# A change to a kernel

A Trainium2 kernel in raw Bass. Each change is traced through the code before it is run; then its result is given, and at the end why.

## The inputs

From the reference program:

~~~python
D_MODEL = 1024
BATCH = 1
SEQ = 256
DEPTH = 2
N_MIXERS = 2
GRID_W = 64
S5_WIDTH = D_MODEL // 2
S5_GROUP = 16
S5_STATE = 64
S5_GROUPS = S5_WIDTH // S5_GROUP
DT_MIN = 1e-3
DT_MAX = 1e-1
N_HEADS = 16
HEAD_DIM = D_MODEL // N_HEADS
WIN_ROWS_MAX = 8
WIN_COLS = 16
Q_COL_BLOCK = 16
COL_BAND = Q_COL_BLOCK + WIN_COLS
N_COL_BLOCKS = GRID_W // Q_COL_BLOCK
N_GROUPS = 4
EXPERTS_PER_GROUP = 8
TOP_K_IN_GROUP = 2
EXPERT_FF = D_MODEL // 4
PLE_DIM = 256
N_S5_LAYERS = (DEPTH + 1) // 2
N_NAT_LAYERS = DEPTH // 2
RMS_EPS = 1e-6
MASK_VALUE = -1e30
kernel_name = "hybrid_s5_natten_hmoe_encoder"
~~~

The reference program's inputs, by name, type and shape:

~~~text
x: float32 [1, 256, 1024]
p: float32 [2, 1, 256, 256]
norm_mix: float32 [2, 1024]
norm_ffn: float32 [2, 1024]
norm_ple: float32 [2, 1024]
s5_w_in: float32 [1, 1024, 512]
s5_lam_re: float32 [1, 2, 32, 64]
s5_lam_im: float32 [1, 2, 32, 64]
s5_log_dt: float32 [1, 2, 32]
s5_b_re: float32 [1, 2, 32, 64, 16]
s5_b_im: float32 [1, 2, 32, 64, 16]
s5_c_re: float32 [1, 2, 32, 16, 64]
s5_c_im: float32 [1, 2, 32, 16, 64]
s5_d: float32 [1, 512]
s5_w_out: float32 [1, 512, 2048]
nat_w_qkv: float32 [1, 1024, 3072]
nat_q_norm: float32 [1, 64]
nat_k_norm: float32 [1, 64]
nat_rpb: float32 [1, 16, 15, 31]
nat_w_o: float32 [1, 1024, 1024]
moe_w_group: float32 [2, 1024, 4]
moe_b_group: float32 [2, 4]
moe_w_expert: float32 [2, 1024, 32]
moe_b_expert: float32 [2, 32]
moe_w_gate: float32 [2, 4, 8, 1024, 256]
moe_w_up: float32 [2, 4, 8, 1024, 256]
moe_w_down: float32 [2, 4, 8, 256, 1024]
ple_w_proj: float32 [2, 256, 1024]
ple_w_gate: float32 [2, 1024, 1024]
~~~

## The kernel

This version passes the check below. Parts that the changes do not touch are left out, as marked.

~~~python
import math
from contextlib import ExitStack
import concourse.bass as bass
from concourse import mybir
F32 = mybir.dt.float32
F32R = mybir.dt.float32r
U32 = mybir.dt.uint32
I32 = mybir.dt.int32
ALU = mybir.AluOpType
ACT = mybir.ActivationFunctionType
AX = mybir.AxisListType
P = 128
# ... lines 13 to 17 left out
SG, SH, SP_ = 32, 16, 64
SW = SG * SH
L = 8
NC_ = T // L
NH, HD, GW, ROWS = 16, 64, 64, 4
# ... lines 23 to 37 left out
MAGIC = 12582912.0
TWO_PI_HI = 6.28125
TWO_PI_LO = 2 * math.pi - 6.28125
TURN = 6.2831850
def bc(ap, axis, n):
    dims = [list(d) for d in ap.ap]
    dims.insert(axis, [0, n])
    return bass.AP(ap.tensor, ap.offset, dims)
def program(nc, I, out):
    ctx = ExitStack()
    with ctx:
        sems = {}
        def S(name):
            if name not in sems:
                sems[name] = ctx.enter_context(nc.semaphore(name))
            return sems[name]
        base = 16512
        addr = [base]
        def at(name, shape, dtype, off):
            return nc.alloc_sbuf_tensor_at(name, shape, dtype, offset=off)
        def new(name, shape, dtype=F32):
            n = 4
            for s in shape[1:]:
                n *= s
            n = (n + 31) // 32 * 32
            t = at(name, shape, dtype, addr[0])
            addr[0] += n
            return t
        ident = new("ident", [P, P])
        tri = new("tri", [P, P], F32R)
        mhalf = new("mhalf", [P, 32])
        ones = new("ones", [P, P], F32R)
        iota_i = at("iota_i", [P, NE], I32, base + 160000)
        row_i = at("row_i", [P, 1], I32, base + 160256)
        iota_e = new("iota_e", [P, NE])
        iota_g = new("iota_g", [P, NE])
        row64 = new("row64", [P, 1])
        gT = new("gT", [P, 6, KD])
        begin_i = new("begin_i", [P, NE], I32)
        tal = new("tal", [P, 2, NE])
        bounds = new("bounds", [P, 2, NP])
        col = new("col", [P, NP])
        wcol = new("wcol", [P, NP])
        ss = new("ss", [P, 4])
        ms = new("ms", [P, 4])
        rstd = new("rstd", [P, 4])
        slot = new("slot", [P, TT, 2])
        frstd = new("frstd", [P, TT])
        fms = new("fms", [P, TT])
# ... lines 87 to 92 stand in the diff
        A_H = A0 + 8192
        hhi = at("hhi", [P, TT, KD, P], F32R, A_H)
        hlo = at("hlo", [P, TT, KD, P], F32R, A_H + 8192)
        A_XG = A_H + 16384
        xg = at("xg", [P, KD, 2 * T], F32, A_XG)
        hf = at("hf", [P, TT, KD, P], F32, A_XG + 8192)
        hsq = at("hsq", [P, TT, D], F32, A_H)
        hT = at("hT", [P, KD, T], F32, A_XG)
        A_HI = A_XG + 32768
        A_O = A_HI + 32768
        ohi = at("ohi", [P, D], F32R, A_H)
        olo = at("olo", [P, D], F32R, A_H + 4096)
        xe = at("xe", [P, 4, KD, CAP], F32, A_O)
        iota_s = at("iota_s", [P, 2 * T], F32, A_O + 4096)
        iota_si = at("iota_si", [P, 2 * T], I32, A_O + 6144)
        diag = at("diag", [P, 2, 2, TT, P], F32, A_O + 4096)
        h = at("h", [P, TT, D], F32, A_O)
        A_S = A_O + 8192
        sel = at("sel", [P, TT, 2 * T], F32R, A_S)
        wrow = at("wrow", [P, 2 * T], F32, A_S)
        wjunk = at("wjunk", [P, 2 * T], F32, A_S + 2048)
        selT = at("selT", [P, 2, T], F32R, A_S + 4096)
        A_W = A_S + 2048 + 4096
        act = at("act", [P, 2, 2, P], F32, A_W)
        actT = at("actT", [P, 2, P], F32, A_W + 2048)
        srow = at("srow", [P, 2 * T], F32, A_W + 3072)
        A_R = A_W + 5632
        RS = 6144
        assert A_R + 4 * RS * 4 <= 229368
        ring = [at(f"ring{s}", [P, RS], F32, A_R + s * RS * 4) for s in range(4)]
        ring += [at(f"ring{4 + s}", [P, RS], F32, A_XG + 16384 + s * RS * 4) for s in range(2)]
        S_OV = 5
        PS = ctx.enter_context(nc.psum_tensor("PS", [P, 8, 512], F32))
        ubias = nc.dram_tensor("ubias", (NH, ROWS * UDC * ROWS), F32, kind="Internal").ap()
        ud = nc.dram_tensor("ud", (SW, T), F32, kind="Internal").ap()
        def kp(w, k):
            return w.rearrange("(p k) n -> p k n", k=k)
        items = []
        def item(s, *parts):
            items.append((s, parts))
            return len(items) - 1
        IT = {}
        IT["w_in"] = item(0, (0, I["s5_w_in"][0].rearrange("(k p) n -> p k n", p=P)))
        wo_s5 = I["s5_w_out"][0].rearrange("(k p) n -> p k n", p=P)
        IT["w_out"] = [item(0, (0, wo_s5[:, :, 0:D])), item(1, (0, wo_s5[:, :, D:2 * D]))]
        moe_item = []
        def moe_items(i, order_):
            moe_item.append(len(items))
            for e in range(NE):
# ... lines 142 to 187 left out
        def arrived(eng, n):
            eng.wait_ge(loaded[items[n][0]], 80 * nth[n])
        def later_arrived(eng, n):
            eng.wait_ge(later[items[n][0]], 32 * nth_moe[n])
        IN_HALVES = (3, 4, NP - 1)
        def in_halves(n):
            return (n - moe_item[0 if n < moe_item[1] else 1]) // 2 in IN_HALVES
        def down_arrived(eng, n):
            eng.wait_ge(down_loaded[items[n][0]], 16 * nth_moe[n])
        GBANK = (0, 1, 2, 3, 6, 7, 0, 1)
        SEEN = NE + 2
        def blocks(i, e, part):
            return SEEN * i + (2 * part + e + 1 if e < 2 else e + 3)
        V_BANK = (0, 5, 0, 2)
        block = ctx.enter_context(nc.Block())
        GD = (2, 3, 4)
        NI = {0: 0, 2: 1, 3: 2, 5: 3}
        x_part = (S("glu_used"), S("wo_used"))
        O1 = A_R + RS * 4
        A_T = A_R + 2 * RS * 4
        s5W = at("s5W", [P, 2, SG, L, SH], F32, A_XG)
        s5V = at("s5V", [P, 2, SG, L, SH], F32, A_HI)
        s5WT = at("s5WT", [P, SG, 2, P], F32, A_T)
        tmp = [at(f"tmp{n}", [P, SG // 2, L, SH], F32, A_T + 32768 + 8192 * n) for n in range(2)]
        s5T = [at("s5T0", [P, SG, P], F32, A_T + 32768), at("s5T1", [P, SG, P], F32, A_T)]
        s5hT = at("s5hT", [P, KD, T], F32, A_H)
        hsq0 = at("hsq0", [P, TT, D], F32, A_XG)
        uT = at("uT", [P, SW // P, L, NC_], F32, A_H)
        us = at("us", [P, SG, NC_], F32, A_H + 4096)
        vS = at("vS", [P, 8, 2, P], F32, A_O)
        braw = at("braw", [P, SP_, SH], F32, A_H + 8192)
        bbar = at("bbar", [P, 2, SG, SH], F32, A_H + 12288)
        stab = at("stab", [P, SG, NC_], F32, A_H + 8192)
        ctab = at("ctab", [P, SG, NC_], F32, A_W)
        rpt = at("rpt", [NH, 2 * WR - 1, 2 * WC - 1], F32, A_S + 4096)
        ubt = at("ubt", [NH, ROWS, UDC, ROWS], F32, A_S)
        dec = at("dec", [P, SG, NC_], F32, O1 + 16384)
        craw = at("craw", [P, 2, 4, 2, SP_], F32, A_R + 16384)
        cT = at("cT", [P, 2, SG, SH], F32, A_R + 16384 + 4096)
        mask = at("mask", [P, P], F32, A_S + 4096)
        lam = at("lam", [SG, 2, 2, SP_], F32, O1)
        ldt = at("ldt", [SG, 2], F32, O1 + 1024)
        ldtb = at("ldtb", [SG, 2, SP_], F32, O1 + 11264)
        pq = at("pq", [P, 14, SG], F32, O1 + 1056)
        lamT = at("lamT", [P, 2, SG], F32, O1 + 2848)
        dtt = at("dtt", [P, SG], F32, O1 + 3104)
        wp_i = at("wp_i", [P, L], I32, O1 + 3232)
        wp = at("wp", [P, L], F32, O1 + 3264)
        cidx_i = at("cidx_i", [P, NC_], I32, O1 + 3296)
        cidx = at("cidx", [P, NC_], F32, O1 + 3424)
        t32 = at("t32", [P, 3, SG], F32, O1 + 3552)
        quarter = at("quarter", [P, 1], F32, O1 + 3936)
        zrow = at("zrow", [1, P], F32, A_S + 5632)
        pw = at("pw", [P, 7, SG, L], F32, O1 + 4096)
        sc = [at(f"sc{n}", [P, SG, NC_], F32, a_) for n, a_ in
              enumerate((A_R + 16384, A_R + 20480, A_O, A_O + 4096, A_H + 12288, O1 + 20480))]
        ys = at("ys", [P, L, 8, SH], F32, A_XG + 24576)
        yT = [at(f"yT{n}", [P, SW // P, T], F32, A_XG + 4096 * n) for n in range(5)]
        glu = [at(f"glu{n}", [P, 512], F32, A_XG + 20480 + 2048 * n) for n in range(2)]
        RX = A_W
        wr = at("wr", [P, KD, NE + NG], F32, A_W + 4096)
        rbias = at("rbias", [P, NE + NG], F32, A_W + 5248)
        lg = at("lg", [P, TT, 40], F32, RX)
        gmx = at("gmx", [P, TT, 8], F32, RX + 320)
        gix = at("gix", [P, TT, 8], U32, RX + 384)
        emx = at("emx", [P, TT, 8], F32, RX + 448)
        eix = at("eix", [P, TT, 8], U32, RX + 512)
        gf = at("gf", [P, TT], F32, RX + 576)
        eid = at("eid", [P, TT, 2], F32, RX + 608)
        gex = at("gex", [P, TT, NG], F32, RX + 640)
        gsum = at("gsum", [P, TT], F32, RX + 672)
        dlt = at("dlt", [P, TT], F32, RX + 704)
        e21 = at("e21", [P, TT], F32, RX + 736)
        wgt = at("wgt", [P, TT, 2], F32, RX + 768)
        ngm = at("ngm", [P, TT], F32, RX + 800)
        den = at("den", [P, TT], F32, RX + 832)
        most = at("most", [1, 8], F32, RX + 864)
        pen = at("pen", [P, TT, NE], F32, RX + 896)
        ml = at("ml", [P, TT, NE], F32, RX + 1152)
        eq = at("eq", [P, TT, 2, NE], F32, RX + 1408)
        low = at("low", [P, TT, 2, NE], F32, RX + 1920)
        ptmp = at("ptmp", [P, TT, 2, NE], F32, RX + 1920)
        mb = at("mb", [P, TT, 2, NE], F32R, RX + 2432)
        msk, below = mb[:, :, 0], mb[:, :, 1]
        okr = at("okr", [P, 2, NP], F32, RX + 2944)
        qk = at("qk", [P, TT, 2 * NH, HD], F32, A_HI)
        vt = at("vt", [P, TT, D], F32, A_HI + 16384)
        sq = at("sq", [P, 2 * NH, HD], F32, A_XG)
        qss = at("qss", [P, TT, 2 * NH], F32, A_W)
        qms = at("qms", [P, TT, 2 * NH], F32, A_W + 256)
        qrs = at("qrs", [P, TT, 2 * NH], F32, A_W + 512)
        qkw = at("qkw", [P, 2], F32, A_W + 1024)
        qT = at("qT", [P, NH // 2, T], F32, A_XG + 16384)
        kT = at("kT", [P, NH // 2, T], F32, A_XG + 24576)
        oT = at("oT", [P, NH // 2, T], F32, A_O)
        bias = at("bias", [P, NPR, NB_, P], F32, A_H)
        maskb = at("maskb", [P, NB_, BC, ROWS], F32, A_S)
        vb = at("vb", [P, 2, D], F32, A_HI + 24576)
        V_OF = ((vt, 0), (vb, 0), (vb, 1), (vt, 1))
        prob = at("prob", [P, 4, NB_, P], F32, A_XG)
        probT = at("probT", [P, 2, NB_, P], F32, A_XG + 8192)
        qkw8 = at("qkw8", [P, 1], F32, A_W + 1248)
        mx = at("mx", [P, 4, NB_], F32, A_W + 1056)
        rs = at("rs", [P, 4, NB_], F32, A_W + 1120)
# ... lines 292 to 339 left out
            def link(ins):
                n[0] += 1
                ins.then_inc(sem, 1)
                eng.wait_ge(sem, n[0])
            return link
        NB = 4
        def store(eng, n, rows):
            c, t = divmod(n, 2)
            cs = slice(512 * c, 512 * c + 512)
# ... lines 349 to 352 left out
        def _(sp):
# ... lines 354 to 373 left out
            def load_pair(n):
# ... lines 375 to 382 left out
                for half in range(2):
                    sp.wait_ge(S("gu_done" if half else "gu_half"), NP * i + e // 2 - 2)
                    for m in (n, n + 1):
                        s, (gate_, up_, down_) = items[m]
                        cs = slice(1024 * half, 1024 * half + 1024)
# ... lines 388 to 418 left out
            uv = ud.rearrange("(g h) (s c) -> s h g c", h=SH, s=L)
            for s in range(L):
                sp.dma_start(us[SH * s:SH * s + SH, :, :], uv[s]).then_inc(S("u_moved"), 16)
# ... lines 422 to 433 left out
            for i in range(2):
                m0 = moe_item[i]
                for e in range(6):
                    if items[m0 + e][0] == 4:
                        if i == 0:
                            sp.wait_ge(S("x_ready"), 1)
                        else:
                            sp.wait_ge(S("pv_done"), NPR)
                    load_gate_up(m0 + e)
                    load_down(m0 + e, True)
                for p in range(3, NP + 1):
                    if p < NP:
                        load_pair(m0 + 2 * p)
                    if p >= 4:
                        load_down(m0 + 2 * p - 2, False)
                        load_down(m0 + 2 * p - 1, False)
                wviews = [I["moe_w_gate"][i].rearrange("g j (p k) n -> p (g j) (k n)", k=KD),
                          I["moe_w_up"][i].rearrange("g j (p k) n -> p (g j) (k n)", k=KD),
                          I["moe_w_down"][i].rearrange("g j (p k) n -> p (g j) (k n)", k=2)]
                def more(n):
                    sp.wait_ge(S(f"ov_free{i}"), n + 1)
                    e = n % NE
                    for c, w in enumerate(wviews):
                        sp.dma_start(ring[S_OV][:, 2048 * c:2048 * c + 2048],
                                     w[:, bass.ds(e, 1), :].rearrange("p e n -> p (e n)"))\
                            .then_inc(S(f"ov_loaded{i}"), 16)
                for n in (IT["ple"][i][1], IT["ple"][i][0], IT["ple"][i][2]):
                    load(n)
                if i == 0:
                    load(IT["qkv"][0])
                sp.wait_ge(S("d_done"), 2 * NP * (i + 1))
                overflow(sp, i, more, lambda: sp.sem_inc(S(f"ov_free{i}"), 1),
                         lambda: sp.wait_ge(S(f"ov_free{i}"), NOV + 1))
                if i == 0:
                    for n in IT["qkv"][1:] + IT["wo"]:
                        load(n)
            for n in range(4):
                store(sp, n, range(ROWS) if n < 3 else (0, 1))
            sp.wait_ge(S("stored"), 64 * ROWS)
        @block.gpsimd
        def _(pool):
            link = seq(pool, S("pool_own"))
            pool.memset(ident[:, :], 0.0)
            pool.memset(mask[:, :], 1.0)
            pool.memset(tri[:, :].bitcast(F32), 1.0)
            link(pool.memset(ones[:, :].bitcast(F32), 1.0))
            pool.affine_select(out=ident[:, :], in_=ident[:, :], compare_op=ALU.not_equal, fill=1.0, base=0,
                               pattern=[[-1, P]], channel_multiplier=1).then_inc(S("ident_ready"), 1)
            pool.affine_select(out=tri[:, :], in_=tri[:, :], compare_op=ALU.is_gt, fill=0.0, base=0,
# ... lines 483 to 488 stand in the diff
            link(pool.iota(cidx_i[64:P, :], pattern=[[-1, NC_]], base=NC_ - 1, channel_multiplier=0))
            link(pool.iota(iota_i[:, :], pattern=[[1, NE]], base=0, channel_multiplier=0))
            for b in (0, 64):
                link(pool.iota(row_i[b:b + 64, :], pattern=[[1, 1]], base=0, channel_multiplier=1))
            pool.tensor_copy(wp[:, :], wp_i[:, :])
            pool.tensor_copy(cidx[:, :], cidx_i[:, :])
            link(pool.tensor_copy(iota_e[:, :], iota_i[:, :]))
            pool.tensor_copy(row64[:, :], row_i[:, :])
            link(pool.tensor_scalar(iota_g[:, :], iota_e[:, :], 1.0 / EG, -0.5 + 0.5 / EG, ALU.mult, ALU.add))
            link(pool.tensor_scalar(iota_g[:, :], iota_g[:, :], MAGIC, None, ALU.add))
            link(pool.tensor_scalar(iota_g[:, :], iota_g[:, :], MAGIC, None, ALU.subtract))
            link(pool.memset(quarter[:, :], TURN / 4))
            link(pool.memset(zrow[:, :], 0.0))
            pool.memset(mhalf[:, :], -0.5).then_inc(S("consts"), 1)
            def norm_pow(n):
                pool.wait_ge(S("ms_ready"), NI[n] + 1)
                m = slice(2 * (NI[n] % 2), 2 * (NI[n] % 2) + TT)
                pool.tensor_tensor(rstd[:, m], ms[:, m], mhalf[:, 0:TT], ALU.pow).then_inc(S("rstd_ready"), 1)
            def moe(i):
                pool.wait_ge(S("router_loaded"), 64 * (i + 1))
                pool.wait_ge(S("gT_loaded"), 80)
                pool.tensor_tensor(wr[:, :, :], wr[:, :, :], bc(gT[:, i, :], 2, NE + NG), ALU.mult)\
                    .then_inc(S("wr_ready"), 1)
                for t in range(TT):
                    pool.wait_ge(S("fms_ready"), TT * i + t + 1)
                    pool.tensor_tensor(frstd[:, t:t + 1], fms[:, t:t + 1], mhalf[:, 0:1], ALU.pow)\
                        .then_inc(S("frstd_ready"), 1)
                pool.wait_ge(x_part[i], 4)
                link(pool.iota(iota_si[:, :], pattern=[[1, 2 * T]], base=0, channel_multiplier=0))
                pool.tensor_copy(iota_s[:, :], iota_si[:, :]).then_inc(S("wr_ready"), 1)
                for t in range(TT):
                    pool.wait_ge(S("hhi_ready"), TT * i + t + 1)
                    pool.tensor_tensor(hlo[:, t], hf[:, t], hhi[:, t].bitcast(F32), ALU.subtract)\
                        .then_inc(S("hlo_ready"), 1)
                pool.wait_ge(S("begin_ready"), i + 1)
                for part in range(2):
                    pool.wait_ge(S("xg_ready"), KD * i + 4 * part + 4)
                    for e in range(2):
                        first = pool.value_load(begin_i[0:1, e:e + 1], min_val=0, max_val=2 * T - CAP)
                        pool.tensor_copy(xe[:, e, 4 * part:4 * part + 4, :],
                                         xg[:, 4 * part:4 * part + 4, bass.ds(first, CAP)]).then_inc(S("xe_ready"), 1)
                pool.wait_ge(S("row_done"), 2 * i + 2)
                for e in range(2, NE):
                    if e >= 4:
                        pool.wait_ge(S("gu_done"), NP * i + (e - 4) // 2 + 1)
                    first = pool.value_load(begin_i[0:1, e:e + 1], min_val=0, max_val=2 * T - CAP)
                    pool.tensor_copy(xe[:, e % 4, :, :], xg[:, :, bass.ds(first, CAP)]).then_inc(S("xe_ready"), 1)
            pool.wait_ge(S("angle_steps"), 3)
            t8, t8n = t32[:, 0], t32[:, 1]
            ct0, ct1 = sc[5][:, :, :], ctab[:, :, :]
            link(pool.tensor_scalar(t8, pq[:, 2], float(L), None, ALU.mult))
            link(pool.tensor_scalar(t8n, t8, MAGIC, None, ALU.add))
            link(pool.tensor_scalar(t8n, t8n, MAGIC, None, ALU.subtract))
            link(pool.tensor_tensor(t8, t8, t8n, ALU.subtract))
            link(pool.tensor_tensor(ct0, bc(t8, 2, NC_), bc(cidx[:, :], 1, SG), ALU.mult))
            link(pool.tensor_scalar(ct1, ct0, MAGIC, None, ALU.add))
            norm_pow(0)
            pool.wait_ge(S("angle_steps"), 4)
            link(pool.tensor_scalar(ct1, ct1, MAGIC, None, ALU.subtract))
            pool.tensor_tensor(ct0, ct0, ct1, ALU.subtract).then_inc(S("cphase_ready"), 1)
            for n in range(8):
                q, c = divmod(n % 4, 2)
                g0 = slice(16 * q, 16 * q + 16)
                dst = (s5W if n < 4 else s5V)[:, c, g0]
                minus = c == (0 if n < 4 else 1)
                pool.wait_ge(S("prod_ready"), n + 1)
                pool.tensor_tensor(dst, dst, tmp[n % 2][:, :, :, :], ALU.subtract if minus else ALU.add)\
                    .then_inc(S("sum_ready"), 1)
            pool.wait_ge(S("sum_ready"), 8)
            pool.wait_ge(S("dec_ready"), 1)
# ... lines 559 to 570 stand in the diff
            pool.dma_start(rpt[:, :, :], I["nat_rpb"][0]).then_inc(S("table_moved"), 16)
            link(pool.memset(ubt[:, :, :, :], 0.0))
            pool.wait_ge(S("table_moved"), 16)
            for rq in range(ROWS):
                src = rpt[:, WR - 1 - rq:WR - 1 - rq + ROWS, :][:, ::-1, ::-1]
                link(pool.tensor_copy(ubt[:, rq, 16:16 + 2 * WC - 1, :], src.rearrange("p k i -> p i k")))
            pool.dma_start(ubias, ubt[:, :, :, :].rearrange("p q i k -> p (q i k)")).then_inc(S("table_moved"), 16)
            pool.wait_ge(S("table_moved"), 32)
            moe(0)
            norm_pow(2)
            pool.wait_ge(S("x_ready"), 2)
            link(pool.memset(maskb[:, :, :, :], 0.0))
            for b in (0, 64):
                def keep(j0, j1, c0, c1, sign, base_):
                    m = maskb[b:b + 64, j0:j1, c0:c1, :]
                    link(pool.affine_select(out=m, in_=m, compare_op=ALU.is_ge, fill=MASKV,
                                            base=base_ + 4 * sign * c0,
                                            pattern=[[0, j1 - j0], [4 * sign, c1 - c0], [0, ROWS]],
                                            channel_multiplier=-sign))
                keep(0, 1, 0, BC, 1, 4 * WC // 2 + 3)
                keep(0, 1, WC, BC, -1, 4 * (WC // 2 - 1))
                keep(1, 3, 0, BC, 1, 3)
                keep(1, 3, 0, BC, -1, 4 * (WC - 1))
                keep(3, 4, 0, WC, 1, 3 - 4 * WC // 2)
                keep(3, 4, 0, BC, -1, 4 * (WC + WC // 2 - 1))
            norm_pow(3)
            pool.wait_ge(S("x_ready"), 3)
            for j in range(NB_):
                for par in range(2):
                    for rq in range(ROWS):
                        off = par * ROWS * UDC * ROWS + rq * UDC * ROWS + ROWS * (QC * j - BAND[j])
                        src = bass.AP(ubias.tensor, off,
                                      [[ROWS, QC], [2 * ROWS * UDC * ROWS, NPR], [1, P]])
                        pool.dma_start(bias[64 * par + rq:64 * par + 64:ROWS, :, j, :], src)\
                            .then_inc(S("bias_loaded"), 16)
            pool.wait_ge(S("bias_loaded"), 16 * NB_ * 2 * ROWS)
            for a in range(NPR):
                pool.tensor_tensor(bias[:, a], bias[:, a], maskb[:, :, :, :].rearrange("p j c r -> p j (c r)")[:, :, ::-1],
                                   ALU.add).then_inc(S("bias_ready"), 1)
            for t in range(TT):
                pool.wait_ge(S("qms_ready"), t + 1)
                pool.tensor_tensor(qrs[:, t, :], qms[:, t, :], mhalf[:, :], ALU.pow)\
                    .then_inc(S("qrs_ready"), 1)
            pool.wait_ge(S("qkv_a"), 6)
            pool.wait_ge(S("qkv_d"), 6)
            for n, (p0, p1, t, src0) in enumerate(((0, 96, 0, 32), (96, P, 1, 0), (0, 32, 0, 96), (32, P, 1, 0))):
                pool.dma_start(vb[p0:p1, n // 2, :], vt[src0:src0 + p1 - p0, t, :]).then_inc(S("v_moved"), 16)
            moe(1)
            norm_pow(5)
        @block.scalar
        def _(ac):
# ... lines 622 to 633 left out
            def raw_hi(d, kq):
                for t in range(TT):
                    ac.wait_ge(S("raw_T"), 4 * d + 2 * kq + t + 1)
                    ac.activation(rawh[d][:, 4 * kq:4 * kq + 4, P * t:P * t + P],
                                  PS[:, NB + 2 * kq + t, :].rearrange("p (k t) -> p k t", k=4),
                                  ACT.Copy).then_inc(S("rawh_ready"), 1)
            def dense_hi(n, c0, c1):
# ... lines 641 to 643 left out
                for c in range(c0, c1):
# ... lines 645 to 647 left out
                    for k in range(2):
                        ins = ac.activation(dwh[:, c, k], dense_w(n, c)[0][:, k], ACT.Copy,
                                            scale=gT[:, g, 2 * c + k:2 * c + k + 1])
                    ins.then_inc(S("dense_hi"), 1)
            def input_rows():
                ac.wait_ge(S("rstd_ready"), 1)
                for t in range(TT):
                    ac.activation(h[:, t, :], x[:, t, :], ACT.Copy, scale=rstd[:, t:t + 1]).then_inc(S("h_ready"), 1)
            def input_evict():
                ac.wait_ge(S("gain_loaded"), 16)
                for k in range(KD):
                    ac.wait_ge(S("h_T"), k // 2 + 1)
                    ac.activation(s5hT[:, k, :], PS[:, 4 + k // 2, T * (k % 2):T * (k % 2) + T], ACT.Copy,
                                  scale=gT[:, 5, k:k + 1]).then_inc(S("hT_a"), 1)
            perm = lambda ap: ap.rearrange("p (j b) -> p b j", j=4)
            ac.wait_ge(S("s5_T"), 1)
            ac.activation(dtt[:, :].rearrange("p (b j) -> p b j", j=4), perm(PS[:, 5, 0:SG]), ACT.Exp)\
                .then_inc(S("dt_ready"), 1)
            ac.wait_ge(S("angle_steps"), 2)
            ac.activation(pq[:, 6], pq[:, 3], ACT.Sin).then_inc(S("trig_ready"), 1)
            ac.activation(pq[:, 7], pq[:, 4], ACT.Sin).then_inc(S("trig_ready"), 1)
            ac.wait_ge(S("angle_steps"), 3)
            ac.activation(pw[:, 5], pw[:, 1], ACT.Sin, scale=TURN).then_inc(S("powx_ready"), 1)
            ac.activation(pw[:, 6], pw[:, 2], ACT.Sin, scale=TURN).then_inc(S("powx_ready"), 1)
            ac.activation(pq[:, 5], pq[:, 0], ACT.Exp).then_inc(S("trig_ready"), 1)
            ac.activation(pw[:, 3], pw[:, 0], ACT.Exp).then_inc(S("powx_ready"), 1)
            ac.activation(pw[:, 4], pw[:, 0], ACT.Exp, scale=-1.0).then_inc(S("powx_ready"), 1)
            link(ac.activation(t32[:, 2], pq[:, 0], ACT.Exp, scale=float(L)))
            norm_sq()
            input_rows()
            input_evict()
            ac.activation(dec[:, :, :], bc(t32[:, 2], 2, NC_), ACT.Copy).then_inc(S("dec_ready"), 1)
            ac.wait_ge(S("cphase_ready"), 1)
            ac.wait_ge(S("s5_T"), 2)
            ac.activation(stab[:, :, :], sc[5][:, :, :], ACT.Sin, scale=TURN)
            link(ac.activation(ctab[:, :, :], sc[5][:, :, :], ACT.Abs))
            ac.activation(ctab[:, :, :], ctab[:, :, :], ACT.Sin, bias=quarter[:, 0:1], scale=-TURN)\
                .then_inc(S("ctab_ready"), 1)
            ac.wait_ge(S("s5_T"), 3)
            for k in range(4):
                ac.activation(uT[:, k].rearrange("p s (r c) -> p s r c", r=ROWS),
                              PS[:, 4 + k // 2, T * (k % 2):T * (k % 2) + T]
                              .rearrange("p (c s r) -> p s r c", s=L, r=ROWS), ACT.Copy).then_inc(S("uT_part"), 1)
            for c in range(2):
                ac.wait_ge(S("c_T"), c + 1)
                ac.activation(cT[:, c].rearrange("p (b j) h -> p j b h", j=4),
                              PS[:, 6 + c, :].rearrange("p (j b h) -> p j b h", j=4, h=SH), ACT.Copy)\
                    .then_inc(S("cT_ready"), 1)
            def weights_T(n):
                ac.wait_ge(S("W_T"), n + 1)
                ac.activation(s5WT[:, 2 * n:2 * n + 2].rearrange("p g r n -> p (g r n)"), PS[:, 2 + n % 2, :], ACT.Copy)\
                    .then_inc(S("WT_ready"), 1)
            def inputs(m):
                ac.wait_ge(S("v_done"), m + 1)
                ac.activation(vS[:, 2 * m:2 * m + 2].rearrange("p b r n -> p (b r n)"), PS[:, V_BANK[m], :], ACT.Copy)\
                    .then_inc(S("vS_ready"), 1)
            for n in range(10):
                weights_T(n)
            inputs(0)
            inputs(1)
            for n in range(10, 16):
                weights_T(n)
            inputs(2)
# ... lines 711 to 718 stand in the diff
                              PS[:, 6 + k, :].rearrange("c (g s h) -> c g s h", g=4, s=L),
                              ACT.Copy).then_inc(S("ys_part"), 1)
            def gelu_tanh(k):
                ac.wait_ge(S("inner_ready"), k + 1)
                ac.activation(yT[3][:, k, :], yT[2][:, k, :], ACT.Tanh, scale=math.sqrt(2 / math.pi))\
                    .then_inc(S("tanh_ready"), 1)
            y_evict(0)
            y_evict(1)
            for k in range(4):
                gelu_tanh(k)
            def square(i, t):
                ac.wait_ge(x_part[i], 2 * t + 2)
                ac.activation(hsq[:, t, :], x[:, t, :], ACT.Square, accum_out=fss[:, t:t + 1]).then_inc(S("fss_ready"), 1)
            def x_evict(i, t):
                ac.wait_ge(S("x_T"), 2 * (TT * i + t) + 1)
                ac.activation(hT[:, 0:4, P * t:P * t + P], PS[:, 2 * t, :].rearrange("p (k t) -> p k t", k=4),
                              ACT.Copy).then_inc(S("xT_a"), 1)
            def token_split(i, t):
                ac.wait_ge(S("frstd_ready"), TT * i + t + 1)
                link(ac.activation(hf[:, t], x[:, t, :].rearrange("p (a k) -> p k a", k=KD), ACT.Copy,
                                   scale=frstd[:, t:t + 1]))
                ac.activation(hhi[:, t], hf[:, t], ACT.Copy).then_inc(S("hhi_ready"), 1)
            for n in range(4):
                ac.wait_ge(S("glu_done"), n + 1)
                if n >= 2:
                    ac.wait_ge(S("glu_used"), n - 1)
                ac.activation(glu[n % 2][:, :], PS[:, 5 + 2 * (n % 2), :], ACT.Sigmoid).then_inc(S("sig_ready"), 1)
                if n == 1:
                    square(0, 0)
                elif n == 2:
                    x_evict(0, 0)
                    token_split(0, 0)
            def gather_evict(i, k):
                ac.wait_ge(S("gather_done"), KD * i + k + 1)
                ac.activation(xg[:, k, :], PS[:, GBANK[k], :], ACT.Copy, scale=gT[:, i, k:k + 1])\
                    .then_inc(S("xg_ready"), 1)
            def silu(i, p):
                ac.wait_ge(S("gu_done"), NP * i + p + 1)
                if p >= 2:
                    ac.wait_ge(S("act_T"), NP * i + p - 1)
                ac.activation(act[:, p % 2], PS[:, 0, 0:FF].rearrange("p (f k) -> p k f", k=2), ACT.Silu)\
                    .then_inc(S("silu_ready"), 1)
            def out_hi(i, p):
                for n in range(2):
                    ac.wait_ge(S("d_done"), 2 * (NP * i + p) + n + 1)
                    if n == 0 and NP * i + p:
                        ac.wait_ge(S("comb_done"), NP * i + p)
                    ac.activation(ohi[:, 512 * n:512 * n + 512], PS[:, 2 + n, :], ACT.Copy)\
                        .then_inc(S("ohi_ready"), 1)
            def moe(i):
# ... lines 769 to 785 left out
                ac.activation(pT[:, :, :].rearrange("p k t -> p (k t)"), PS[:, 0, :], ACT.Copy).then_inc(S("pT_ready"), 1)
# ... lines 787 to 793 left out
            def ple(i):
# ... lines 795 to 803 left out
                def sigmoid(n):
# ... lines 805 to 812 left out
                    ac.activation(sg[n % 2][:, :], PS[:, 4 + n, :], ACT.Sigmoid,
                                  scale=rstd[:, 2 + t:3 + t]).then_inc(S("sg_ready"), 1)
# ... lines 815 to 832 left out
            for w in range(7):
                if 0 < w < 6:
                    dense_hi(IT["qkv"][w], 0, 4)
                if w:
# ... lines 837 to 841 left out
                    ac.activation(dst, PS[:, 2 * (v_ % 2), :], ACT.Copy, scale=rstd[:, 0:1]).then_inc(S("qkv_a"), 1)
# ... lines 843 to 850 left out
            link(ac.activation(qkw8[:, :], qkw[:, 0:1], ACT.Copy, scale=1 / math.sqrt(HD)))
            for t in range(TT):
                for n in range(2):
                    ac.wait_ge(S("q_T"), 2 * t + n + 1)
                    ac.activation(qT[:, 4 * n:4 * n + 4, P * t:P * t + P],
                                  PS[:, 4 + n, :].rearrange("p (a t) -> p a t", a=4), ACT.Copy,
                                  scale=qkw8[:, 0:1]).then_inc(S("qT_ready"), 1)
            for a in range(NPR + 2):
# ... lines 859 to 863 left out
                if a >= 2:
# ... lines 865 to 868 left out
                    ac.activation(probT[:, b % 2].rearrange("p j q -> p (j q)"), PS[:, 2 + b % 2, :], ACT.Copy)\
# ... lines 870 to 877 left out
        def _(ve):
# ... lines 879 to 882 left out
            def mean_raw(d):
                ve.wait_ge(S("ss_ready"), TT * (d + 2))
                m = slice(2 * ((d + 1) % 2), 2 * ((d + 1) % 2) + TT)
# ... lines 886 to 907 left out
            link(ve.tensor_copy(lamT[:, :, :].rearrange("p c (b j) -> p c b j", j=4),
                                PS[:, 4, 0:2 * SG].rearrange("p (c j b) -> p c b j", c=2, j=4)))
# ... lines 910 to 921 left out
            link(tt(pw[:, 1], bc(v[2], 2, L), bc(wp[:, :], 1, SG), ALU.mult))
            tt(pw[:, 0], bc(v[0], 2, L), bc(wp[:, :], 1, SG), ALU.mult)
# ... lines 924 to 946 left out
            pwP = PS[:, 0:2, :].rearrange("p b (c g l) -> p b c g l", c=2, l=L)
# ... lines 948 to 956 left out
            cr, ci = bc(v[11], 2, SH), bc(v[12], 2, SH)
# ... lines 958 to 967 left out
            for n in range(8):
                q, c = divmod(n % 4, 2)
                gg = slice(16 * q, 16 * q + 16)
# ... lines 971 to 978 left out
                tt(dst, bc(f0, 2, L), bc(w[:, c, gg], 3, SH), ALU.mult)
                tt(tmp[n % 2][:, :, :, :], bc(f1, 2, L), bc(w[:, 1 - c, gg], 3, SH), ALU.mult)\
                    .then_inc(S("prod_ready"), 1)
            def mask_T(n):
                ve.wait_ge(S("T_done"), 2 * n + 1)
                tt(s5T[0][:, 4 * n:4 * n + 4, :], PS[:, 2 * (n % 2), :].rearrange("p (g n) -> p g n", g=4),
# ... lines 985 to 990 left out
            mr, mi, qr, qi, ta, tb = [sc[n][:, :, :] for n in range(6)]
# ... lines 992 to 994 left out
            link(tt(tb, vr, S_, ALU.mult))
            tt(mr, mr, ta, ALU.add)
            link(tt(mi, mi, tb, ALU.subtract))
# ... lines 998 to 1000 left out
            N = SG * NC_
# ... lines 1002 to 1019 left out
            tt(tb, qi, C_, ALU.mult).then_inc(S("S_ready"), 1)
# ... lines 1021 to 1029 left out
            def gelu_outer(k):
# ... lines 1031 to 1033 left out
                tt(y4.rearrange("p (c s r) -> p s r c", s=L, r=ROWS), y3.rearrange("p (s r c) -> p s r c", s=L, r=ROWS),
                   y1.rearrange("p (s r c) -> p s r c", s=L, r=ROWS), ALU.mult).then_inc(S("gelu_ready"), 1)
# ... lines 1036 to 1098 left out
            def bounds_of(i):
# ... lines 1100 to 1105 left out
                for h_ in range(2):
                    b = slice(CAP * h_, CAP * h_ + CAP)
# ... lines 1108 to 1111 left out
                link(tt(okr[:, 0, :], col[:, :], bounds[:, 1, :], ALU.is_ge))
# ... lines 1113 to 1153 left out
            def out_lo(i, p):
                for n in range(2):
                    ve.wait_ge(S("ohi_ready"), 2 * (NP * i + p) + n + 1)
                    cs = slice(512 * n, 512 * n + 512)
                    tt(olo[:, cs], PS[:, 2 + n, :], ohi[:, cs].bitcast(F32), ALU.subtract)\
                        .then_inc(S("olo_ready"), 1)
            def moe(i):
# ... lines 1161 to 1184 left out
                def more(n):
# ... lines 1186 to 1198 left out
                    tt(ov1[0:CAP, :], ocol[0:CAP, :], b, ALU.is_ge)
# ... lines 1200 to 1332 left out
        def _(pe):
# ... lines 1334 to 1351 left out
            def dense_unit(n, b0, c, k, t):
                d = norm_of(n)
                r = slice(P * t, P * t + P)
# ... lines 1355 to 1380 left out
            for c in range(2):
                pe.transpose(PS[:, 4, SG * c:SG * c + SG], lam[:, c].rearrange("g d p -> g (d p)"), ident[0:SG, 0:SG])
            pe.wait_ge(S("angle_steps"), 1)
            pe.transpose(PS[:, 5, 0:SG], ldtb[:, :, :].rearrange("g d p -> g (d p)"), ident[0:SG, 0:SG]).then_inc(S("s5_T"), 1)
            pe.wait_ge(S("b_loaded"), 32)
            pick = ident[:, :].rearrange("k (c d j b) -> k c d b j", c=2, d=2, j=4)
            for hh in range(SH):
# ... lines 1388 to 1407 left out
                ins.then_inc(S("c_T"), 1)
            def weights_T(n):
                pe.wait_ge(S("sum_ready"), 2 * (n // 8) + 2)
                if n >= 2:
                    pe.wait_ge(S("WT_ready"), n - 1)
                for gg in range(2):
                    for c in range(2):
                        o_ = 256 * gg + 128 * c
                        ins = pe.transpose(PS[:, 2 + n % 2, o_:o_ + P],
                                           s5W[:, c, 2 * n + gg].rearrange("p l h -> p (l h)"), ident[:, :])
                ins.then_inc(S("W_T"), 1)
            def inputs(m):
                pe.wait_ge(S("WT_ready"), 4 * m + 4)
                if m == 0:
                    pe.wait_ge(S("prod_ready"), 4)
                elif m == 1:
                    pe.wait_ge(S("uT_part"), 4)
                elif m == 2:
                    pe.wait_ge(S("vS_ready"), 1)
                for b in (2 * m, 2 * m + 1):
                    for j in range(4):
                        ins = mm(PS[NC_ * j:NC_ * j + NC_, V_BANK[m], 256 * (b % 2):256 * (b % 2) + 256],
                                 us[:, 8 * j + b, :], s5WT[:, 4 * b + j].rearrange("p r n -> p (r n)"),
                                 start=True, stop=True)
                ins.then_inc(S("v_done"), 1)
            def inputs_T(m):
                pe.wait_ge(S("vS_ready"), m + 1)
                for b in (2 * m, 2 * m + 1):
                    for c in range(2):
                        ins = pe.transpose(PS[:, 4 + 2 * c + b // 4, P * (b % 4):P * (b % 4) + P], vS[:, b, c],
                                           ident[:, :])
                ins.then_inc(S("v_T"), 1)
            for n in range(10):
                weights_T(n)
            pe.wait_ge(S("u_moved"), 16 + 16 * L)
            inputs(0)
            inputs(1)
            for n in range(10, 12):
                weights_T(n)
            inputs_T(0)
            for n in range(12, 16):
                weights_T(n)
            inputs_T(1)
            inputs(2)
            inputs(3)
            inputs_T(2)
            inputs_T(3)
            pe.wait_ge(S("prod_ready"), 8)
            def T_products(n):
# ... lines 1457 to 1463 stand in the diff
                            hf = slice(64 * d, 64 * d + 64)
                            ins = mm(PS[:, 2 * (n % 2) + d, P * gg:P * gg + P],
                                     s5W[hf, c, 4 * n + gg].rearrange("p l h -> p (l h)"),
                                     s5V[hf, c, 4 * n + gg].rearrange("p l h -> p (l h)"), start=c == 0, stop=c == 1)
                            if (gg, c) == (3, 1):
                                ins.then_inc(S("T_done"), 1)
            def outputs(b, lhs, rhs, last):
                for j in range(4):
                    g = 4 * b + j
                    ins = mm(PS[NC_ * j:NC_ * j + NC_, 6 + b // 4, P * (b % 4):P * (b % 4) + P], lhs(j, b), rhs(g),
                             start=False, stop=last and b % 4 == 3)
                if last and b % 4 == 3:
                    ins.then_inc(S("y_done"), 1)
            def direct(b):
                pe.wait_ge(S("T0_ready"), b + 1)
                pe.wait_ge(S("T1_ready"), b + 1)
                for d in range(2):
                    outputs(b, lambda j, b_: us[:, 8 * j + b_, :], lambda g: s5T[d][:, g, :], False)
            def from_states(w, n):
                pe.wait_ge(S("S_ready"), w + 1)
                for b in range(8):
                    outputs(b, lambda j, b_: sc[n][:, 4 * b_ + j, :],
                            lambda g: s5V[:, w // 2, g].rearrange("p l h -> p (l h)"), w == 3)
            for n in range(SG // 4 + 2):
                if n < SG // 4:
                    T_products(n)
                if n == 1:
                    pe.wait_ge(S("T0_ready"), 1)
                    pe.wait_ge(S("consts"), 1)
                    for k in range(2):
                        mm(PS[:, 6 + k, :].rearrange("p (b n) -> p b n", b=4), zrow[:, :],
                           bc(ones[0:1, :].bitcast(F32), 1, 4), start=True, stop=False)
                if n >= 2:
                    if n == SG // 4 + 1:
                        from_states(0, 0)
                        from_states(1, 4)
                    direct(n - 2)
            from_states(2, 1)
            from_states(3, 5)
            pe.wait_ge(S("ys_part"), 2)
            for s in range(L):
                for j in range(4):
                    r = slice(NC_ * j, NC_ * j + NC_)
                    ins = mm(PS[:, j, NC_ * s:NC_ * s + NC_], ys[r, s].rearrange("c g h -> c (g h)"), ident[r, r],
                             start=True, stop=True)
            ins.then_inc(S("s5_T"), 1)
            arrived(pe, IT["w_out"][0])
            arrived(pe, IT["w_out"][1])
            def x_T(i, t):
# ... lines 1513 to 1744 left out
            def scores(a):
                if a >= 3:
                    pe.wait_ge(S("sb_ready"), a - 2)
                for j in range(NB_):
                    for par in range(2):
                        r = slice(64 * par, 64 * par + 64)
# ... lines 1751 to 1760 left out
            def values(a):
# ... lines 1762 to 1766 left out
                for j, (v_, n) in enumerate(V_OF):
                    for par in range(2):
                        r = slice(64 * par, 64 * par + 64)
# ... lines 1770 to 1813 left out
~~~

## The check

Each version is built for the chip and then run in the instruction-level simulator with its race detector on. The run must end, and the outputs must be finite and agree with the reference within bounds. A version can fail by a data race, a semaphore race, a deadlock, NaN or inf, wrong values, a read of memory that it has not written, or a refusal by the build. The simulator fills memory that was never written with NaN and refuses most reads of bytes that still belong to an earlier tile. The race detector takes semaphore waits and drains, with what follows from them, as order. Queue order serves between TensorE's matmuls and transposes, except in the row-tile case below; on another engine it does not order a compute instruction's write after an earlier compute instruction's read, whatever the distance. It also counts as data races, when nothing orders them, two engines on one PSUM bank and 32-partition quadrant, reads included; two matmuls from different row tiles of one tiling mode into one bank and quadrant; and two Pool instructions in which different Q7 cores both read or both write the same 16 partitions, the cores being counted from each operand's start partition. A wait on an engine's compute instruction covers its earlier compute instructions. Most reads of SBUF or PSUM bytes last written under another tensor's name are refused, padding included.

## Change 1, to the kernel above

~~~diff
--- before.py
+++ after.py
@@ -87,6 +87,7 @@
         fss = new("fss", [P, TT])
         many = new("many", [1, 1], I32)
         dskip = new("dskip", [P, SW // P])
+        low_l = new("low_l", [P, L])
         assert addr[0] <= base + 4096, addr[0] - base
         A0 = base + 4096
         x = at("x", [P, TT, D], F32, A0)
@@ -483,6 +484,9 @@
                                pattern=[[1, P]], channel_multiplier=-1)
             link(pool.affine_select(out=mask[:, :], in_=mask[:, :], compare_op=ALU.is_ge, fill=0.0,
                                     base=SH - 1, pattern=[[SH, L], [0, SH]], channel_multiplier=-1))
+            link(pool.memset(low_l[:, :], 1.0))
+            link(pool.affine_select(out=low_l[:, :], in_=low_l[:, :], compare_op=ALU.is_ge, fill=0.0, base=0,
+                                    pattern=[[-SH, L]], channel_multiplier=1))
             link(pool.iota(wp_i[0:64, :], pattern=[[-1, L]], base=L - 1, channel_multiplier=0))
             link(pool.iota(wp_i[64:P, :], pattern=[[1, L]], base=0, channel_multiplier=0))
             link(pool.iota(cidx_i[0:64, :], pattern=[[1, NC_]], base=0, channel_multiplier=0))
@@ -559,12 +563,6 @@
             link(pool.memset(dec[0:64, :, NC_ - 1:NC_], 0.0))
             pool.memset(dec[64:P, :, 0:1], 0.0).then_inc(S("dec_ready"), 1)
             pool.wait_ge(S("dec_ready"), 2)
-            for n in range(SG // 4):
-                pool.wait_ge(S("T1_raw"), n + 1)
-                tb = s5T[1][:, 4 * n:4 * n + 4, :]
-                pool.affine_select(out=tb, in_=tb, compare_op=ALU.is_ge, fill=0.0, base=0,
-                                   pattern=[[0, 4], [-SH, L], [0, SH]], channel_multiplier=1)\
-                    .then_inc(S("T1_ready"), 1)
             pool.wait_ge(S("T1_ready"), SG // 4)
             pool.wait_ge(S("ctab_ready"), 1)
             pool.wait_ge(S("y_done"), 1)
@@ -711,8 +709,12 @@
             inputs(3)
             for n in range(SG // 4):
                 ac.wait_ge(S("T_done"), 2 * n + 2)
-                ac.activation(s5T[1][:, 4 * n:4 * n + 4, :].rearrange("p g n -> p (g n)"),
-                              PS[:, 2 * (n % 2) + 1, :], ACT.Copy).then_inc(S("T1_raw"), 1)
+                for l in range(L):
+                    ls = slice(SH * l, SH * l + SH)
+                    ins = ac.activation(s5T[1][:, 4 * n:4 * n + 4, ls],
+                                        PS[:, 2 * (n % 2) + 1, :].rearrange("p (g n) -> p g n", g=4)[:, :, ls],
+                                        ACT.Copy, scale=low_l[:, l:l + 1])
+                ins.then_inc(S("T1_ready"), 1)
             def y_evict(k):
                 ac.wait_ge(S("y_done"), k + 1)
                 ac.activation(ys[:, :, 4 * k:4 * k + 4, :].rearrange("c s g h -> c g s h"),
@@ -1457,7 +1459,7 @@
                 pe.wait_ge(S("sum_ready"), 6 + 2 * (n // (SG // 8)))
                 if n >= 2:
                     pe.wait_ge(S("T0_ready"), n - 1)
-                    pe.wait_ge(S("T1_raw"), n - 1)
+                    pe.wait_ge(S("T1_ready"), n - 1)
                 for gg in range(4):
                     for c in range(2):
                         for d in range(2):
~~~

### Trace

1. The diff, hunk by hunk.
 - Allocation: `low_l`, [P, 8] F32, is added at the end of the packed region.
 - Pool setup: a memset to 1.0 and an `affine_select` on `low_l`, both linked.
 - Pool, after `dec_ready`: the loop of eight `affine_select` on `s5T[1]` goes, with its waits on `T1_raw` and its increments of `T1_ready`.
 - ScalarE: one Copy per n from PSUM bank 2*(n%2)+1 becomes eight Copies of 16 columns, each with `scale=low_l[:, l:l+1]`; the last increments `T1_ready`.
 - TensorE: `T_products` waits on `T1_ready` at n-1 instead of `T1_raw`.

2. Space. With NE=32 and NP=16, the bytes per partition are:
 - ident, tri and ones: 1536.
 - mhalf, iota_e and iota_g: 384.
 - row64: 32, and gT: 192.
 - begin_i: 128, tal: 256, bounds: 128, col and wcol: 128.
 - ss, ms, rstd, slot, frstd, fms, fss, many and dskip: 9 × 32 = 288.

 The sum is 3072, and `low_l` adds 32, giving 3104. `assert addr[0] <= base + 4096` holds. `A0` is fixed at base + 4096, so nothing else moves, and the two overlays formed from `base` sit at +160000 and +160256.

3. Does the new mask hold the old predicate? The removed select kept an element where p - 16*l >= 0, over `[[0, 4], [-SH, L], [0, SH]]` with multiplier 1. The new one uses `[[-SH, L]]`, base 0, multiplier 1, so column l is 1 where p >= 16*l. At l=0 all 128 partitions keep. At l=3 partitions 48 to 127 keep. At l=7 partitions 112 to 127 keep. The column index in `s5T` is 16*l + h, since its right operand is `"p l h -> p (l h)"`, and `ls` covers exactly that block. The two masks agree.

4. Are the two Pool instructions ordered with each other? The memset is inside `link`, which increments `pool_own` and waits for it, and the select is linked too. The select reads and writes `low_l` in place from partition 0, so each core keeps its own partitions. The neighbours before and after are the linked mask select and the linked iota on `wp_i`. Nothing overlaps there.

5. Does ScalarE read `low_l` before Pool has finished it? No wait names the buffer. In the loop ScalarE first runs `ac.wait_ge(S("T_done"), 2 * n + 2)`. TensorE raises `T_done` only after `pe.wait_ge(S("sum_ready"), 6 + 2 * (n // (SG // 8)))`, which is 6 for n=0. Pool raises `sum_ready` in its later eight-step loop, after the linked select had been waited for. The chain runs from the select through Pool's own wait, `sum_ready` and `T_done` to the activation. ScalarE also waited for `cphase_ready`, another later Pool increment. The bytes are initialised and ordered.

6. Is the operand legal? The ScalarE page of the Trainium skill gives scale as an immediate or a per-partition [128,1] pointer operand. The column slice is [P, 1], in fp32. Input and output are both [P, 4, 16], the input read from one PSUM bank. GpSimd touches only SBUF here. The form matches `input_rows`, which also uses Copy with a column scale.

7. Semaphore values by hand.
 - n=0: ScalarE waits for `T_done` 2. TensorE increments at (gg, c) = (3, 1) for d=0 and d=1, so both halves are done. Eight activations run, and `ins` after the inner loop is l=7, raising `T1_ready` to 1. The wait on it covers the seven earlier ones.
 - n=1: `T_done` 4 leads to `T1_ready` 2.
 - n=2 on TensorE: the wait for `T1_ready` 1 means n=0 has left bank 1, which is then rewritten.
 - n=5: the wait for 4 means n=0..3 are drained, and bank 3 last belonged to n=3.
 - n=7: the wait for 6 covers n=5. ScalarE finishes at 8.

 The bank swap is protected on each trip.

8. Could the counter be met by different increments? Pool's increments are deleted, so the printed code raises it only from ScalarE. `direct(b)` waits for b+1, and Pool's retained wait for `SG // 4` asks 8. Each equals the ScalarE total at the right point.

9. Could a cycle arise? ScalarE's loop waits only for TensorE. TensorE at n=2 needs `T1_ready` 1, raised after the T_products of n=0, already issued. `direct(0)`, also at n=2, needs `T1_ready` 1 and `T0_ready` 1. At the end `direct(7)` at n=9 needs 8, which follows T_products(7) issued at n=7. Pool no longer stands in this chain. No printed line still waits on `T1_raw`; left-out lines cannot be examined.

10. Are the bytes of `s5T[1]` safe, and completely written? It lies at A_T over the first half of `s5WT`. TensorE reads `s5WT` in `inputs(m)`, issued before T_products. The Trainium skill's TensorE page says matmuls complete in program order, so `T_done` covers those reads. ScalarE's own `s5WT` writes were waited for by TensorE through `WT_ready` before those reads. For each n, eight blocks of 16 fill all 128 columns of four groups, so all 32 groups are written under this name. The eight outputs are disjoint, leaving no write after write.

11. What else did the removed Pool loop order? After it Pool waits for `T1_ready` 8, `ctab_ready` and `y_done` 1, then loads `rpt` over `mask` and `zrow`. `y_done` 1 comes from `from_states` with w=3, after every `direct`, which waited for `T0_ready` 8. So the masked VectorE work, and TensorE's `zrow` reads, are finished. Pool's `dec` memsets stay under `dec_ready`, still waited for before this point.

12. Can multiplication by zero make NaN where filling did not? The raw bank is fully written by matmuls, with `start=c == 0`. An infinity in the upper half would be needed. The factors are exponentials of at most seven discretised steps (`wp` runs 0 to 7), either sign. With time steps near DT_MAX = 0.1 and ordinary decay rates these remain small; the exact inputs are not printed. Kept elements are multiplied by exactly 1.0, so values are unchanged.

13. Weighing. No fault follows from the printed lines. The riskiest new access is ScalarE's read of `low_l`, and it is closed by `pe.wait_ge(S("sum_ready"), ...)` ahead of `T_done`. Remaining doubt lies in left-out lines that might name `T1_raw`, and in extreme input magnitudes. The forecast is a pass.

Verdict before the run: it passes the check (chance of passing: 92 in 100).

### Result

The version passed the check. It also gave the right result on a Trainium2 chip.

## Why change 1 passed

A near version failed with a data race:

~~~text
RaceCondition: Single-core race (core 0)
WRITE(ring1_95) without proper synchronization with prior op READ(low_l_135) which is Activation instruction #52, but this WRITE is only synchronized with Activation instructions through #31. The current op is SDMA packets on HWDGE queue of SP (qSPDynamicHW) engines 0,1,2,3,4,5,6,7,8,9,10,11,12,13,14,15 (#35 on engine 0).
Prior Instruction I-2072 : ACT Activation wait:S[T_done]>=2 out=[dt.float32@s5T1_107_set:[[4096, 128], [128, 4], [1, 16]]] in=[dt.float32@PS_set+512:[[4096, 128], [128, 4], [1, 16]], 0, dt.float32@low_l_135_set:[[8, 128], [1, 1]], 0] func=ActivationFunctionType.Copy 
[cut]
~~~

From that version to this one:

~~~diff
--- before.py
+++ after.py
@@ -88,4 +88,5 @@
         many = new("many", [1, 1], I32)
         dskip = new("dskip", [P, SW // P])
+        low_l = new("low_l", [P, L])
         assert addr[0] <= base + 4096, addr[0] - base
         A0 = base + 4096
@@ -238,5 +239,4 @@
         t32 = at("t32", [P, 3, SG], F32, O1 + 3552)
         quarter = at("quarter", [P, 1], F32, O1 + 3936)
-        low_l = at("low_l", [P, L], F32, O1 + 3968)
         zrow = at("zrow", [1, P], F32, A_S + 5632)
         pw = at("pw", [P, 7, SG, L], F32, O1 + 4096)
~~~

The place where this could most easily have broken is the lifetime of the mask bytes. ScalarE reads `low_l` late, during all eight trips of `T_products`, when SP is already loading weights into the rings.

Here `low_l = new("low_l", [P, L])` puts it in the packed region. By recount, its 32 bytes sit at `base` + 3072 to `base` + 3104, taking NE = 32 and NP = 16. The assert keeps that region below `A0`, and the printed overlays and rings start at or above `A0`. No load into a printed ring or overlay can land on it.

The near version used `at("low_l", [P, L], F32, O1 + 3968)`. `O1` is `A_R + RS * 4`, exactly the offset of `ring1`, so the 32 bytes lay inside that 24576-byte slot. The message shows an SP queue DMA writing `ring1_95` while ordered only through Activation #31. The read of `low_l_135` is Activation #52, the n=0 activation waiting on `T_done` >= 2. The SP wait itself is left out. The rule, that a DMA write needs a wait covering another engine's earlier compute reads of its bytes, comes from the message.

Reading before the bytes were written is closed by Pool's linked select, then `sum_ready`, then `T_done`. The chip also gave the right result.

The trace in hindsight. Step 2 decided the case without saying so: it places `low_l` in the packed region below `A0`, which is what keeps ring loads off it. The trace never asked which later write could land on those bytes while ScalarE still reads them; its riskiest access, first write before first read, was a different one, correctly closed by step 5. The recount gives 3072 + 32 = 3104, with NE and NP from left-out lines.

Steps 8 and 9 left open whether unseen lines use `T1_raw` or `T1_ready`; the pass settles that nothing there hangs or races in the simulator. Step 12 guessed at input magnitudes; the agreeing outputs settle it for the test's inputs only.

To carry over. When a change adds a buffer that an engine reads late in a phase, compare its byte range with every ring or overlay loaded by DMA, and check that the load's wait covers the last new read, as well as checking that it is written before the first.
